# A change to a kernel

A Trainium2 kernel in Tile for eight cores. Each change is traced through the code before it is run; then its result is given, and at the end why.

## The inputs

From the reference program:

~~~python
D_MODEL = 1024
BATCH = 1
SEQ = 1024
DEPTH = 1
GRID_W = 64
CTX_LEN = 256
MLSTM_HEADS = 8
MLSTM_DH = 128
MLSTM_W = MLSTM_HEADS * MLSTM_DH
MLSTM_CHUNK = 64
GLA_HEADS = 4
GLA_DK_HEAD = 128
GLA_DV_HEAD = 256
GLA_DK = GLA_HEADS * GLA_DK_HEAD
GLA_DV = GLA_HEADS * GLA_DV_HEAD
GLA_RANK = 16
GLA_TAU = 16.0
GLA_CHUNK = 16
D_FF = 2816
ALPHA = (2.0 * DEPTH) ** 0.25
BETA = (8.0 * DEPTH) ** -0.25
EPS = 1e-5
SPLITS = (MLSTM_W, MLSTM_W, MLSTM_W, MLSTM_W, 4 * MLSTM_HEADS, GLA_DK, GLA_DK, GLA_DV, GLA_DV, 2 * GLA_RANK, D_MODEL, D_MODEL)
N_IN = sum(SPLITS)
kernel_name = 'hybrid_mlstm_gla_convglu_prefix'
_first_inputs = setup_float32
_narrow_inputs = setup_float32
~~~

The reference program's inputs, by name, type and shape, before any split over the cores:

~~~text
x: bfloat16 [1, 1024, 1024]
c: bfloat16 [1, 1024]
ctx: bfloat16 [1, 256, 1024]
c_ctx: bfloat16 [1024]
w_mod: bfloat16 [1, 1024, 6144]
b_mod: bfloat16 [1, 6144]
w_in: bfloat16 [1, 1024, 9280]
b_in: bfloat16 [1, 9280]
conv_qk: bfloat16 [1, 3, 2048]
gla_gate_w_fwd: bfloat16 [1, 16, 512]
gla_gate_b_fwd: bfloat16 [1, 512]
gla_gate_w_bwd: bfloat16 [1, 16, 512]
gla_gate_b_bwd: bfloat16 [1, 512]
mlstm_norm_g: bfloat16 [1, 1024]
gla_norm_g: bfloat16 [1, 1024]
w_branch_mlstm: bfloat16 [1, 1024, 1024]
w_branch_gla: bfloat16 [1, 1024, 1024]
w_out: bfloat16 [1, 1024, 1024]
ln1_g: bfloat16 [1, 1024]
ln1_b: bfloat16 [1, 1024]
w_up: bfloat16 [1, 1024, 5632]
b_up: bfloat16 [1, 5632]
ffn_conv_w: bfloat16 [1, 3, 3, 2816]
ffn_conv_b: bfloat16 [1, 2816]
w_down: bfloat16 [1, 2816, 1024]
b_down: bfloat16 [1, 1024]
ln2_g: bfloat16 [1, 1024]
ln2_b: bfloat16 [1, 1024]
~~~

## The kernel

This version passes the check below. Parts that the changes do not touch are left out, as marked.

~~~python
import numpy as np
import ml_dtypes
import concourse.bass as bass
from concourse import mybir
from concourse.libnrt import PhysicalAddress, get_dma_mask_from_physical, logical_to_physical_core_id
BF = mybir.dt.bfloat16
F32 = mybir.dt.float32
U8 = mybir.dt.uint8
U16 = mybir.dt.uint16
AF = mybir.ActivationFunctionType
OP = mybir.AluOpType
ALL = [list(range(8))]
ALPHA = 2.0 ** 0.25
EPS = 1e-5
BFNP = ml_dtypes.bfloat16
def input_shard_spec():
    return {}
def _tables():
    eye = np.eye(128, dtype=np.float32)
    rev = eye[::-1].copy()
    s = np.arange(128)[:, None]
    t = np.arange(128)[None, :]
# ... lines 23 to 48 left out
def kernel(tc, ins, outs):
# ... lines 50 to 54 left out
    V, S, G, T, D = nc.vector, nc.scalar, nc.gpsimd, nc.tensor, nc.sync
# ... lines 56 to 62 left out
    dm_d = nc.inline_tensor(dm_np, name="t_dm")
    why = "the index is below 8"
    def lim(v, hi):
        return nc.s_assert_within(v, 0, hi, skip_runtime_bounds_check_because=why)
    pid = D.partition_id()
    dr = D.snap(pid & 1)
# ... lines 69 to 72 left out
    vpid = V.partition_id()
    vdr = V.snap(vpid & 1)
    spid = S.partition_id()
    sdr = S.snap(spid & 1)
    NEUTRAL = (AF.Copy, AF.Identity, AF.Square, AF.Abs)
    ep = {"pre": None, "cur": []}
    nosync = mybir.DependencyInfo(mybir.DependencyClass.NoSync, mybir.DependencyReason.DATA)
    def after(a, b):
        tc.add_manual_dep(a.ins, b.ins.name, nosync, reason="order")
    def epoch(name):
        p = S.preload_act_table_set(name)
        for i in ep["cur"]:
            after(p, i)
        if ep["pre"] is not None:
            after(p, ep["pre"])
        ep["pre"], ep["cur"] = p, []
    def act(out, in_, func, **kw):
        i = S.activation(out=out, in_=in_, func=func, **kw)
        if func not in NEUTRAL:
            after(i, ep["pre"])
            ep["cur"].append(i)
        return i
    from contextlib import ExitStack
    with ExitStack() as es:
        keep = es.enter_context(tc.sbuf_pool(name="keep", bufs=1))
        pp = es.enter_context(tc.psum_pool(name="pp", bufs=1))
        cnt = [0]
        BUFS = {"A": 3, "M": 3, "B": 2}
        stream = ["any"]
        def bank(shape, dt=F32):
            cnt[0] += 1
            t = stream[0] if stream[0] != "any" else "AMBAMBAM"[cnt[0] % 8]
            return pp.tile(shape, dt, tag=t, bufs=BUFS[t], name=f"bank{cnt[0]}")
        def tl(pool, shape, dt, name, **kw):
            return pool.tile(shape, dt, name=name, **kw)
        ph1 = ExitStack()
        p1 = ph1.enter_context(tc.sbuf_pool(name="p1", bufs=1))
        def x2(shape, name, dt=BF):
            return tl(p1, shape, dt, name, tag="xc", bufs=11)
        def w4(shape, name, dt=F32):
            return tl(p1, shape, dt, name, tag="w4", bufs=2)
        def w2(shape, name):
            return tl(p1, shape, BF, name, tag="w2", bufs=6)
        def scr(shape, name):
            return tl(p1, shape, F32, name, tag="scr", bufs=1)
        def chunked(src, n0, n):
            return src[:, n0:n0 + n].rearrange("(k p) n -> p k n", p=128) if isinstance(n0, int) else src[:, bass.ds(n0, n)].rearrange("(k p) n -> p k n", p=128)
        epoch("exp_and_others")
        crows = tl(keep, [16, 128], BF, "crows")
        D.dma_start(out=crows[0:8, :], in_=ins["c"][0, :].rearrange("(k p) -> k p", p=128))
        D.dma_start(out=crows[8:16, :], in_=ins["c_ctx"][:].rearrange("(k p) -> k p", p=128))
# ... lines 124 to 126 left out
        D.dma_start(out=bmr[:], in_=ins["b_mod"][0, :].rearrange("(g h p) -> g h p", h=8, p=128)[:, bass.ds(pid, 1), :].rearrange("g h p -> g (h p)"))
# ... lines 128 to 131 left out
        D.dma_start(out=cb[:, 0:2, :].rearrange("p a f -> p (a f)"), in_=cb_d[:, 0:256])
        ident, jrev = cb[:, 0, :], cb[:, 1, :]
        rmat = tl(keep, [128, 128], BF, "rmat")
        D.dma_start(out=rmat[:], in_=r2_d[bass.ds(dr, 1), :, :].rearrange("a p f -> (a p) f"))
        NV = 420
# ... lines 137 to 140 left out
        D.dma_start(out=wv[:, :, 0:256], in_=chunked(w_in[0], hh * 256 + 5152, 256))
        D.dma_start(out=wv[:, :, 256:384], in_=chunked(w_in[0], pid * 128 + 2048, 128))
        D.dma_start(out=wg32[:], in_=chunked(w_in[0], 4096, 32))
        D.dma_start(out=wv[:, :, 388:420], in_=chunked(w_in[0], 7200, 32))
        for t, o, n, st in ((bg32, 0, 32, 4096), (bv, 0, 256, hh * 256 + 5152), (bv, 256, 128, pid * 128 + 2048), (bv, 388, 32, 7200)):
# ... lines 146 to 157 left out
        D.dma_start(out=gw[0:16, :], in_=ins["gla_gate_w_fwd"][0, :, bass.ds(hh * 128, 128)])
        D.dma_start(out=gw[16:32, :], in_=ins["gla_gate_w_bwd"][0, :, bass.ds(hh * 128, 128)])
        D.dma_start(out=gw[32:33, :], in_=ins["gla_gate_b_fwd"][0:1, bass.ds(hh * 128, 128)])
        D.dma_start(out=gw[33:34, :], in_=ins["gla_gate_b_bwd"][0:1, bass.ds(hh * 128, 128)])
        dmask = tl(p1, [34, 2], F32, "dmask")
        D.dma_start(out=dmask[:], in_=dm_d[bass.ds(dr, 1), :, :].rearrange("a p f -> (a p) f"))
        cf = tl(p1, [128, 3, 128], F32, "cf")
        D.dma_start(out=cf[:].rearrange("p a f -> p (a f)"), in_=cf_d[:, :])
        wqg, wkg = w2([128, 8, 128], "wqg"), w2([128, 8, 128], "wkg")
        for j, wt in ((1, wkg), (0, wqg)):
            D.dma_start(out=wt[:], in_=chunked(w_in[0], hh * 128 + 4128 + 512 * j, 128))
        wq, wk = w2([128, 8, 128], "wq"), w2([128, 8, 128], "wk")
        for j, wt in ((1, wk), (0, wq)):
            D.dma_start(out=wt[:], in_=chunked(w_in[0], pid * 128 + 1024 * j, 128))
        xown = tl(keep, [128, 1024], BF, "xown")
        D.dma_start(out=xown[:], in_=ins["x"][0, bass.ds(pid * 128, 128), :])
# ... lines 174 to 177 left out
        wo = x2([128, 8, 128], "wo")
        def wfull(src, name):
            r = []
            for hf in range(2):
                w = tl(keep, [128, 8, 512], BF, f"{name}{hf}", tag="wst", bufs=5)
                D.dma_start(out=w[:], in_=src[:, hf * 512:(hf + 1) * 512].rearrange("(k p) n -> p k n", p=128))
                r.append(w)
            return r
        D.dma_start(out=wo[:], in_=chunked(w_in[0], pid * 128 + 3072, 128))
# ... lines 187 to 190 left out
        V.scalar_tensor_tensor(out=cs[:, 1, :], in0=cs[:, 0, :], scalar=1.0, in1=crows[:], op0=OP.add, op1=OP.mult)
        csb = tl(keep, [16, 128], BF, "csb")
        V.tensor_scalar(out=csb[:], in0=cs[:, 1, :], scalar1=0.5, scalar2=None, op0=OP.mult)
        ps = bank([128, 2, 8])
        T.matmul(ps[:].rearrange("p a b -> p (a b)"), lhsT=csb[:], rhs=cb[0:16, 0, 0:16], start=True, stop=True)
        sc_t = tl(keep, [128, 2, 8], BF, "sc_t")
        V.tensor_copy(out=sc_t[:], in_=ps[:])
        V.tensor_copy(out=scb[:], in_=sc_t[:, 0, :].rearrange("p (k a) -> p k a", a=1).to_broadcast([128, 8, 128]))
        col = tl(keep, [128, 16], F32, "col")
        ps = bank([128, 6])
        T.matmul(ps[:], lhsT=bmr[:], rhs=cb[0:6, 0, 0:6], start=True, stop=True)
        V.tensor_copy(out=col[:, 0:6], in_=ps[:])
        ps = bank([128, 2, 2])
# ... lines 204 to 207 left out
        V.tensor_scalar(out=mod_my[:, 0, :], in0=ps[:, 0, :], scalar1=col[:, 0:1], scalar2=None, op0=OP.add)
        V.tensor_scalar(out=mod_my[:, 1, :], in0=ps[:, 1, :], scalar1=col[:, 1:2], scalar2=1.0, op0=OP.add, op1=OP.add)
        mod1 = tl(p1, [128, 8, 4], F32, "mod1")
        with tc.collective(replica_groups=ALL, shared_outs=[mod1[:]], sems=1) as cc:
            inc = cc.remote_dma_broadcast_einops(mod1[:], mod_my[:].rearrange("p a b -> p (a b)"), remote_sem=cc.sems[0], repeat="R p f -> S p R f")
            cc.wait_inc(cc.sems[0], inc, acquire=[mod1[:]])
            trig = [i for i in nc.cur_bb.bb.instructions if i.engine == mybir.EngineType.Pool][-1]
        rowf = tl(keep, [12, 384], BF, "rowf")
# ... lines 216 to 243 left out
        gmod = tl(keep, [128, 8, 260], BF, "gmod")
        recv_g = tl(keep, [128, 8, 256], BF, "recv_g")
        recv_m = tl(keep, [128, 8, 128], BF, "recv_m")
        cx = ExitStack()
        cc = cx.enter_context(tc.collective(replica_groups=ALL, shared_outs=[pv[:], pkq[:], gmod[:], recv_g[:], recv_m[:]], sems=4))
# ... lines 249 to 252 left out
        ut = tl(keep, [128, 8, 1280], BF, "ut", tag="ut")
        def transpose8(src, ident_):
            r = []
            for hf in range(2):
                ps = bank([128, 4, 128])
                for i in range(4):
                    k = hf * 4 + i
                    T.matmul(ps[:, i, :], lhsT=src[:, k * 128:(k + 1) * 128], rhs=ident_, start=True, stop=True)
                r.append(ps)
            return r
        AFF = {1: (0, 256, 1), 5: (256, 512, 0), 9: (768, 512, 0)}
# ... lines 264 to 279 left out
        vm = tl(p1, [128, 10, 130], BF, "vm")
        graw = tl(p1, [128, 10, 36], F32, "graw")
        rb = tl(p1, [128, 10, 32], BF, "rb")
        G.memset(vm[:, :, 128:130], 1.0)
        def v_chunk(c):
            o = 0 if c < 6 else 256
            ps = bank([128, NV])
            for k in range(8):
                T.matmul(ps[:, o:NV], lhsT=ut[:, k, c * 128:(c + 1) * 128], rhs=wv[:, k, o:NV], start=(k == 0), stop=(k == 7))
            V.tensor_tensor(out=graw[:, c, :], in0=ps[:, 384:420], in1=bv[:, 384:420], op=OP.add)
            V.tensor_tensor(out=vm[:, c, 0:128], in0=ps[:, 256:384], in1=bv[:, 256:384], op=OP.add)
            if c < 6:
                V.tensor_tensor(out=vg[:, c, :], in0=ps[:, 0:256], in1=bv[:, 0:256], op=OP.add)
        for c in range(6):
            v_chunk(c)
        ps = bank([128, 10])
        T.matmul(ps[:], lhsT=rowa[:], rhs=cb[0:16, 0, 6:16], start=True, stop=True)
        V.tensor_copy(out=col[:, 6:16], in_=ps[:])
        stream[0] = "B"
        qg = tl(p1, [128, 1024], BF, "qg", tag="qg")
        kg = tl(p1, [128, 1280], BF, "kg")
        for wt, dst, j, rng in ((wkg, kg, 1, ((0, 256, 0), (256, 512, 256))), (wqg, qg, 0, ((256, 512, 0),))):
# ... lines 302 to 306 left out
        for arm in tc.SwitchCoreId([mybir.EngineType.Pool], n=128):
# ... lines 308 to 311 left out
            for dst, src in ((pv[:], vg[:, 2:6, :]), (pkq[:, 0, :], kg[:, 256:768]), (pkq[:, 1, :], qg[:, 0:512])):
                cc.remote_dma(dst, src, remote_sem=cc.sems[3], pid=pa.pnc, routing_id=pa.rid, dma_engine_mask=mask)
            cc.wait_inc(cc.sems[3], 3 * get_dma_mask_from_physical(to, mine).bit_count(), acquire=[pv[:], pkq[:]])
        stream[0] = "any"
        for c in range(6, 10):
# ... lines 317 to 320 left out
        G.tensor_copy(out=kg[:, 768:1280], in_=pkq[:, 0, ::-1])
        G.tensor_copy(out=qg[:, 512:1024], in_=pkq[:, 1, ::-1])
        stream[0] = "A"
# ... lines 324 to 326 left out
        V.tensor_scalar(out=gws[:], in0=gw[:], scalar1=dmask[:, 0:1], scalar2=None, op0=OP.mult)
# ... lines 328 to 341 left out
        stream[0] = "M"
# ... lines 343 to 355 left out
        P = 64
# ... lines 357 to 362 left out
        V.tensor_tensor_scan(out=fl[:], data0=ones[0:P, :], data1=lf[:], initial=0.0, op0=OP.mult, op1=OP.subtract)
        al = tl(p1, [P, 128], F32, "al")
        V.tensor_tensor(out=al[:], in0=gps[0][0:P, :], in1=fl[:], op=OP.subtract)
        cm = tl(p1, [P, 128], F32, "cm")
        V.tensor_tensor_scan(out=cm[:], data0=ones[0:P, :], data1=al[:], initial=-1e30, op0=OP.mult, op1=OP.max)
        ps = bank([128, 1])
        T.matmul(ps[0:P, :], lhsT=ltri[0:P, 0:P], rhs=fl[:, 127:128], start=True, stop=True)
        pcol = tl(p1, [P, 4], F32, "pcol")
        V.tensor_copy(out=pcol[:, 0:1], in_=ps[0:P, :])
        V.tensor_tensor(out=pcol[:, 1:2], in0=cm[:, 127:128], in1=pcol[:, 0:1], op=OP.subtract)
        ps = bank([1, 64])
# ... lines 374 to 377 left out
        V.tensor_tensor_scan(out=mr[:, 0, :], data0=mr[:, 3, :], data1=ps[:], initial=-1e30, op0=OP.add, op1=OP.max)
        V.tensor_scalar(out=mr[:, 0, :], in0=mr[:, 0, :], scalar1=0.0, scalar2=None, op0=OP.max)
        V.tensor_copy(out=mr[:, 1, 1:10], in_=mr[:, 0, 0:9])
        V.tensor_copy(out=mr[:, 1, 33:42], in_=mr[:, 0, 32:41])
        V.tensor_tensor(out=mr[:, 2, :], in0=mr[:, 0, :], in1=mr[:, 1, :], op=OP.subtract)
        ps = bank([128, 2])
        T.matmul(ps[0:P, 0:1], lhsT=mr[:, 1, :], rhs=ones[0:1, 0:1], start=True, stop=True)
        T.matmul(ps[0:P, 1:2], lhsT=mr[:, 2, :], rhs=ones[0:1, 0:1], start=True, stop=True)
        V.tensor_copy(out=pcol[:, 2:4], in_=ps[0:P, 0:2])
        bcol = tl(p1, [P, 1], F32, "bcol")
        V.tensor_tensor(out=bcol[:], in0=pcol[:, 0:1], in1=pcol[:, 2:3], op=OP.add)
        ps = bank([128, 64])
# ... lines 390 to 394 left out
        kw = tl(p1, [P, 128], F32, "kw")
# ... lines 396 to 401 left out
        V.tensor_scalar(out=kw[:], in0=ap_[:], scalar1=pcol[:, 3:4], scalar2=None, op0=OP.subtract)
        ps = bank([128, 3, 64])
# ... lines 404 to 413 left out
        V.tensor_copy(out=dhl[0:P, :], in_=dd[:])
        V.tensor_tensor(out=dlo[:], in0=dd[:], in1=dhl[0:P, :], op=OP.subtract)
        V.tensor_copy(out=dhl[64:128, :], in_=dlo[:])
        ahl = tl(p1, [128, 128], BF, "ahl")
        V.tensor_scalar(out=ahl[0:P, :], in0=ap_[:], scalar1=-1.0, scalar2=None, op0=OP.mult)
        V.scalar_tensor_tensor(out=dlo[:], in0=ap_[:], scalar=-1.0, in1=ahl[0:P, :], op0=OP.mult, op1=OP.subtract)
        V.tensor_copy(out=ahl[64:128, :], in_=dlo[:])
# ... lines 421 to 467 left out
        kst = w2([128, 10, 128], "kst")
        def ks_transpose(cs):
            ps = bank([128, 4, 128])
            n = len(cs)
            for i, c in enumerate(cs):
                T.matmul(ps[:, i, :], lhsT=ks[:, c, :], rhs=ident, start=True, stop=True)
            act(kst[:, cs[0]:cs[0] + n, :], ps[:, 0:n, :], AF.Copy)
        def gstate(c):
            ps = bank([128, 256])
            T.matmul(ps[:], lhsT=kst[:, c, :], rhs=vg[:, c, :], start=True, stop=True)
            if c == 0:
                V.tensor_copy(out=sgf[:], in_=ps[:])
            else:
                V.scalar_tensor_tensor(out=sgf[:], in0=sgf[:], scalar=gdec[:, c:c + 1], in1=ps[:], op0=OP.mult, op1=OP.add)
            if c == 0:
                return None
            sb = tl(p1, [128, 256], BF, "sgb", bufs=3)
            G.tensor_copy(out=sb[:], in_=sgf[:])
            return sb
# ... lines 487 to 489 left out
        for grp in range(2):
# ... lines 491 to 535 left out
            for i in range(4):
# ... lines 537 to 545 left out
                if c < 9:
                    sb = gstate(c)
        cc.wait_inc(cc.sems[0], cinc[0], acquire=[gmod[:]])
        cinc.append(cc.remote_dma_broadcast_einops(recv_g[:], stage_g[:], remote_sem=cc.sems[1], rearrange="R p S f -> S p R f"))
        stream[0] = "M"
# ... lines 551 to 625 left out
        side, late = [], {}
        def sides():
            for i in range(3):
                wt = (w_z, w_ga, late.get("gb"))[i]
# ... lines 630 to 656 left out
        gen = sides()
        def fill(n):
            for _ in range(n):
                next(gen, None)
        orders = [list(range(10)), [1, 0] + list(range(9, 1, -1))]
        sfs = [tl(p1, [128, 129], F32, f"sf{d}") for d in range(2)]
        for idx in range(9):
            for d in range(2):
# ... lines 665 to 671 left out
                if idx >= 1:
                    sb = sball[:, d * 8 + idx - 1, :]
                    G.tensor_copy(out=sb[:, 0:129], in_=sf[:])
                    states[d][orders[d][idx + 1]] = sb
            fill(1)
        qs_ = []
        for d in range(2):
            q = x2([128, 1024], f"qs{d}")
            for hf in range(2):
                sl = slice(hf * 512, hf * 512 + 512)
                G.tensor_tensor(out=q[:, sl], in0=qt[:, sl], in1=wbs[d][:, sl], op=OP.mult)
            qs_.append(q)
        pts = [x2([128, 8, 128], f"pt{d}") for d in range(2)]
        for hf in range(2):
            ps = bank([128, 4, 128])
            for i in range(4):
                j = hf * 4 + i
                T.matmul(ps[:, i, :], lhsT=kt[:, 256 + j * 128:384 + j * 128], rhs=qt[:, j * 128:(j + 1) * 128], start=True, stop=True)
            for d in range(2):
                V.tensor_tensor(out=pts[d][:, hf * 4:hf * 4 + 4, :], in0=ps[:], in1=es_[d][:, hf * 4:hf * 4 + 4, :], op=OP.mult)
        cc.wait_inc(cc.sems[1], cinc[1], acquire=[recv_g[:]])
        stage_m = tl(p1, [128, 8, 128], BF, "stage_m", tag="qg")
        hs = w4([128, 8, 128], "hs")
        mv = tl(p1, [128, 8, 2], F32, "mv")
        mh = tl(p1, [128, 8], F32, "mh")
        V.memset(mh[:], -0.5)
        rs = tl(p1, [128, 2, 8], F32, "rs")
        xg = x2([128, 1024], "xg")
        def gla_norm():
            was, stream[0] = stream[0], "A"
            mh1 = late["mh1"] = tl(keep, [128, 4], F32, "mh1")
            V.memset(mh1[:], -0.5)
            gsum = []
            for hf in range(2):
                ps = bank([128, 2, 256])
                T.matmul(ps[:], lhsT=ident, rhs=recv_g[:, 4 * hf:4 * hf + 4:2, :], start=True, stop=False)
                T.matmul(ps[:], lhsT=jrev, rhs=recv_g[:, 4 * hf + 1:4 * hf + 4:2, :], start=False, stop=True)
                gsum.append(ps)
            ss = tl(keep, [128, 4], F32, "ss")
            sq = tl(keep, [128, 256], BF, "sq")
            for h in range(4):
                act(sq[:], gsum[h // 2][:, h % 2, :], AF.Square, accum_out=ss[:, h:h + 1])
            V.tensor_scalar(out=ss[:], in0=ss[:], scalar1=1.0 / 256.0, scalar2=EPS, op0=OP.mult, op1=OP.add)
            G.tensor_tensor(out=ss[:], in0=ss[:], in1=mh1[:], op=OP.pow)
            for h in range(4):
                o = xg[:, h * 256:(h + 1) * 256]
                if h % 2:
                    V.tensor_scalar(out=o, in0=gsum[h // 2][:, h % 2, :], scalar1=ss[:, h:h + 1], scalar2=None, op0=OP.mult)
                else:
                    act(o, gsum[h // 2][:, h % 2, :], AF.Copy, scale=ss[:, h:h + 1])
            stream[0] = was
        gla_norm()
        stream[0] = "A"
        gzt = side[0]
        xgt = x2([128, 8, 128], "xgt")
        for hf, ps in enumerate(transpose8(xg, ident)):
            V.tensor_tensor(out=xgt[:, hf * 4:hf * 4 + 4, :], in0=ps[:], in1=gzt[:, hf * 4:hf * 4 + 4, :], op=OP.mult)
        stream[0] = "M"
        for hf in range(2):
            for j in range(hf * 4, hf * 4 + 4):
                c = 2 + j
                ps = bank([128, 2, 256])
                for d in range(2):
                    T.matmul(ps[:, d, 0:129], lhsT=pts[d][:, j, :], rhs=vm[:, c, 0:129], start=True, stop=False)
                    T.matmul(ps[:, d, 0:129], lhsT=qs_[d][:, j * 128:(j + 1) * 128], rhs=states[d][c][:, 0:129], start=False, stop=True)
                rd = tl(p1, [128, 2], F32, "rd", bufs=3)
                act(rd[:], ps[:, :, 128], AF.Abs)
                V.tensor_tensor(out=rd[:], in0=rd[:], in1=em2[:, j, :], op=OP.max)
                V.reciprocal(out=rd[:], in_=rd[:])
                th = tl(p1, [128, 128], F32, "th", bufs=2)
                act(th[:], ps[:, 0, 0:128], AF.Copy, scale=rd[:, 0:1])
                V.scalar_tensor_tensor(out=hs[:, j, :], in0=ps[:, 1, 0:128], scalar=rd[:, 1:2], in1=th[:], op0=OP.mult, op1=OP.add)
                st = tl(p1, [128, 6], F32, "bst", bufs=3)
                V.bn_stats(out=st[:], in_=hs[:, j, :])
                V.bn_aggr(out=mv[:, j, :], in_=st[:])
                fill(1)
            r4s = rs[:, 0, hf * 4:hf * 4 + 4]
            V.tensor_scalar(out=r4s, in0=mv[:, hf * 4:hf * 4 + 4, 1], scalar1=EPS, scalar2=None, op0=OP.add)
            G.tensor_tensor(out=r4s, in0=r4s, in1=mh[:, 0:4], op=OP.pow)
            V.scalar_tensor_tensor(out=rs[:, 1, hf * 4:hf * 4 + 4], in0=mv[:, hf * 4:hf * 4 + 4, 0], scalar=-1.0, in1=r4s, op0=OP.mult, op1=OP.mult)
        for j in range(8):
            t1 = tl(p1, [128, 128], BF, "hn", bufs=2)
            if j in (5, 7):
                V.tensor_scalar(out=t1[:], in0=hs[:, j, :], scalar1=rs[:, 0, j:j + 1], scalar2=rs[:, 1, j:j + 1], op0=OP.mult, op1=OP.add)
            else:
                act(t1[:], hs[:, j, :], AF.Identity, scale=rs[:, 0, j:j + 1], bias=rs[:, 1, j:j + 1])
            ps = bank([128, 128])
            T.matmul(ps[:], lhsT=t1[:], rhs=ident, start=True, stop=True)
            last_m = V.tensor_tensor(out=stage_m[:, bass.ds(slots[j], 1), :].rearrange("p a f -> p (a f)"), in0=ps[:], in1=ogt[:, j * 128:(j + 1) * 128], op=OP.mult)
            fill(1)
        cinc.append(cc.remote_dma_broadcast_einops(recv_m[:], stage_m[:], remote_sem=cc.sems[2], rearrange="R p S f -> S p R f"))
        fill(99)
        gzt, tga, tgb = side
        w_bg, w_bm = late["bg"], late["bm"]
        cc.wait_inc(cc.sems[2], cinc[2], acquire=[recv_m[:]])
        cx.close()
        gmc2 = tl(keep, [128, 8, 2], F32, "gmc2")
        V.tensor_tensor(out=gmc2[:], in0=gmod[:, :, 256:258], in1=gmod[:, :, 258:260], op=OP.add)
        us = tl(keep, [128, 8], F32, "us")
        ub = tl(keep, [128, 8], F32, "ub")
        V.tensor_tensor(out=us[:], in0=colb[:, 34:42], in1=gmc2[:, :, 1], op=OP.mult)
        V.tensor_tensor(out=ub[:], in0=colb[:, 42:50], in1=gmc2[:, :, 1], op=OP.mult)
        V.tensor_tensor(out=ub[:], in0=ub[:], in1=gmc2[:, :, 0], op=OP.add)
        w_o2 = []
        for hf in range(2):
            w = tl(p1, [128, 8, 512], BF, "w_o20", tag="w8") if hf == 0 else tl(keep, [128, 8, 512], BF, "w_o21", tag="wst", bufs=5)
            D.dma_start(out=w[:], in_=ins["w_out"][0, :, hf * 512:hf * 512 + 512].rearrange("(k p) n -> p k n", p=128))
            w_o2.append(w)
            for k in range(0, 8, 2):
                w4d = w[:, k:k + 2, :].rearrange("p k (a f) -> p k a f", f=128)
                i = V.tensor_tensor(out=w4d, in0=w4d, in1=gmod[:, hf * 4:hf * 4 + 4, 0:128].rearrange("p (o a) f -> p o a f", o=1).to_broadcast([128, 2, 4, 128]), op=OP.mult)
                after(i, last_m)
        stream[0] = "A"
        mh1 = late["mh1"]
        mixg = x2([128, 8, 128], "mixg")
        mixt = x2([128, 8, 128], "mixt")
        def wproj(wt, hf, rhs):
            ps = bank([128, 4, 128])
            for b in range(4):
                for k in range(8):
                    T.matmul(ps[:, b, :], lhsT=wt[hf][:, k, b * 128:(b + 1) * 128], rhs=rhs(k), start=(k == 0), stop=(k == 7))
            return ps
        for hf in range(2):
            ps = wproj(w_bg, hf, lambda k: xgt[:, k, :])
            hs_ = slice(hf * 4, hf * 4 + 4)
            V.scalar_tensor_tensor(out=mixg[:, hs_, :], in0=tgb[:, hs_, :], scalar=1.0, in1=ps[:], op0=OP.add, op1=OP.mult)
        for hf in range(2):
            ps = wproj(w_bm, hf, lambda k: recv_m[:, k, ::-1] if k % 2 else recv_m[:, k, :])
            hs_ = slice(hf * 4, hf * 4 + 4)
            t1 = tl(p1, [128, 4, 128], BF, "mth", tag="oth", bufs=2)
            V.scalar_tensor_tensor(out=t1[:], in0=tga[:, hs_, :], scalar=1.0, in1=ps[:], op0=OP.add, op1=OP.mult)
            V.tensor_tensor(out=mixt[:, hs_, :], in0=t1[:], in1=mixg[:, hs_, :], op=OP.add)
        stream[0] = "any"
        UP = ((0, 32), (32, 32), (64, 64))
        u2a = tl(keep, [128, 2, 8, 256], BF, "u2a", tag="wst", bufs=5)
        u2b = tl(keep, [128, 8, 512], BF, "u2b", tag="wst", bufs=5)
        u2 = [u2a[:, 0, :, :], u2a[:, 1, :, :], u2b[:]]
        cx = ExitStack()
        cu = cx.enter_context(tc.collective(replica_groups=ALL, shared_outs=u2, sems=3))
        incs = []
        lst1 = tl(keep, [128, 2, 6], F32, "lst1")
        mv1 = tl(keep, [128, 4], F32, "mv1")
        pso = [bank([128, 512]) for hf in range(2)]
        for hf in range(2):
            T.matmul(pso[hf][:], lhsT=ident, rhs=xown[:, hf * 512:hf * 512 + 512], start=True, stop=False)
        for k0 in range(0, 8, 4):
            for hf in range(2):
                for k in range(k0, k0 + 4):
                    T.matmul(pso[hf][:], lhsT=mixt[:, k, :], rhs=w_o2[hf][:, k, :], start=False, stop=(k == 7))
        for hf in range(2):
            V.bn_stats(out=lst1[:, hf, :], in_=pso[hf][:])
        V.bn_aggr(out=mv1[:, 0:2], in_=lst1[:].rearrange("p a f -> p (a f)"))
        V.tensor_scalar(out=mv1[:, 2:3], in0=mv1[:, 1:2], scalar1=EPS / ALPHA ** 2, scalar2=None, op0=OP.add)
        G.tensor_tensor(out=mv1[:, 3:4], in0=mv1[:, 2:3], in1=mh1[:, 0:1], op=OP.pow)
        V.scalar_tensor_tensor(out=mv1[:, 2:3], in0=mv1[:, 0:1], scalar=-1.0, in1=mv1[:, 3:4], op0=OP.mult, op1=OP.mult)
        xh1 = tl(keep, [128, 1024], BF, "xh1", tag="uo")
        act(xh1[:, 0:512], pso[0][:], AF.Identity, scale=mv1[:, 3:4], bias=mv1[:, 2:3])
        V.tensor_scalar(out=xh1[:, 512:1024], in0=pso[1][:], scalar1=mv1[:, 3:4], scalar2=mv1[:, 2:3], op0=OP.mult, op1=OP.add)
        u2mt = tl(keep, [128, 2, 8, 64], BF, "u2mt", tag="side0")
        u2f = u2mt[:].rearrange("p i k t -> p (i k t)")
        u2m = [u2f[:, 8 * o:8 * o + 8 * n].rearrange("p (k t) -> p k t", k=8) for o, n in UP]
        xps = transpose8(xh1, ident)
        for i, (t0, n) in enumerate(UP):
            for k in range(8):
                o = u2m[i][:, k, :]
                src = xps[k // 4][:, k % 4, t0:t0 + n]
                if k >= 4:
                    ep["cur"].append(act(o, src, AF.Identity, scale=us[:, k:k + 1], bias=ub[:, k:k + 1]))
                else:
                    last_u = V.tensor_scalar(out=o, in0=src, scalar1=us[:, k:k + 1], scalar2=ub[:, k:k + 1], op0=OP.mult, op1=OP.add)
            incs.append(cu.remote_dma_broadcast_einops(u2[i], u2m[i].rearrange("p k t -> p (k t)"), remote_sem=cu.sems[i], repeat="R p f -> S p R f"))
        for _ in range(11):
            ps = bank([128, 512])
            T.matmul(ps[:], lhsT=ident, rhs=xh1[:, 512:1024], start=True, stop=True)
        for i in range(3):
            cu.wait_inc(cu.sems[i], incs[i], acquire=[u2[i]])
        cx.close()
        epoch("gelu_apprx_tanh_and_others")
        wfn = tl(keep, [128, 8 * 704 + 3072], BF, "wfn", tag="ut")
        wup = wfn[:, 0:5632].rearrange("p (k i n) -> p k i n", k=8, i=2)
        wdn = wfn[:, 5632:8704].rearrange("p (a n) -> p a n", a=3)
        for i in range(2):
            D.dma_start(out=wup[:, :, i, :], in_=chunked(ins["w_up"][0], pid * 352 + 2816 * i, 352))
        D.dma_start(out=wdn[:, 0:2, :], in_=ins["w_down"][0, bass.ds(pid * 352, 256), :].rearrange("(a p) n -> p a n", p=128))
        D.dma_start(out=wdn[0:96, 2, :], in_=ins["w_down"][0, bass.ds(pid * 352 + 256, 96), :])
        lnr = tl(keep, [128, 4, 1024], BF, "lnr", tag="wst", bufs=5)
        for i, n in enumerate(("ln1_g", "ln1_b", "ln2_g", "ln2_b")):
            D.dma_start(out=lnr[:, i, :], in_=ins[n][0:1, :].to_broadcast([128, 1024]))
        MT = (128, 128, 96)
        colf = tl(keep, [128, 3, 12], F32, "colf")
# ... lines 862 to 871 left out
        ph1.close()
        p2 = es.enter_context(tc.sbuf_pool(name="p2", bufs=1, reuse_waits="tile"))
        bdn = tl(p2, [128, 1024], BF, "bdn")
        G.dma_start(out=bdn[:], in_=ins["b_down"][0:1, :].to_broadcast([128, 1024]))
# ... lines 876 to 889 left out
        EARLY = ((3, 4, 5), (0, 1, 2, 6, 7, 8))
        LATE = (((), ()), ((0, 1, 2), ()), ((0, 1, 2, 6, 7, 8), (3, 4, 5)))
        accb = [tl(p2, [128, 2, 8, 64], BF, f"accb{m}") for m in range(3)]
        def tapview(m, par, tap):
            dy, dx = tap // 3, tap % 3
            return gpad[m][0:MT[m], par + dy:min(par + dy + 16, 18):2, dx:dx + 64]
        def up(ps, i, gv, m):
            t0, n = UP[i]
            t0 = 0 if i == 2 else t0
            for k in range(8):
                T.matmul(ps[0:MT[m], :, t0:t0 + n], lhsT=wup[:, k, gv, m * 128:m * 128 + MT[m]],
                         rhs=u2[i][:, :, k * n:(k + 1) * n], start=(k == 0), stop=(k == 7))
        accs = {}
        def conv_dve(m, par, taps, first, last):
            n = MT[m]
            if first:
# ... lines 906 to 915 left out
        for i, gv, m in [(i, gv, m) for i in range(2) for gv in range(2) for m in range(3)]:
# ... lines 917 to 935 left out
            if gv == 0:
                for par in range(2):
                    taps = (EARLY if i == 0 else LATE[m])[par]
                    if taps and i == 1 and m == 2 and par == 1:
                        acc = accs[m, par][0:n, :, :]
                        for tap in taps:
# ... lines 942 to 944 left out
                            o_ = accb[m][0:n, par, :, :] if tap == taps[-1] else acc
                            G.tensor_tensor(out=o_, in0=acc, in1=t1[0:n, :, :], op=OP.add)
                    elif taps:
                        conv_dve(m, par, taps, i == 0, i == 1 or not LATE[m][par])
        actv = [tl(p2, [128, 16, 64], BF, f"actv{m}") for m in range(3)]
        for m in range(3):
            n = MT[m]
            for par in range(2):
                rest = [t for t in range(9) if t not in EARLY[par] + LATE[m][par]]
                ge = tl(p2, [128, 8, 64], BF, "ge", bufs=3)
                src = accb[m][0:n, par, :, :]
                if rest:
                    ps = bank([128, 8, 64])
                    for j, tap in enumerate(rest):
                        T.matmul(ps[0:n, :, :], lhsT=dg[0:n, 9 * m + tap, 0:n], rhs=tapview(m, par, tap), start=(j == 0), stop=False)
                    T.matmul(ps[0:n, :, :], lhsT=ident[0:n, 0:n], rhs=src, start=False, stop=True)
                    src = ps[0:n, :, :]
                act(ge[0:n, :, :], src, AF.Gelu_apprx_tanh, bias=colf[0:n, m, 9:10])
                V.tensor_tensor(out=actv[m][0:n, par:16:2, :], in0=ge[0:n, :, :], in1=val[m][0:n, par:16:2, :], op=OP.mult)
        hb = tl(p2, [128, 1024], F32, "hb")
        t1 = tl(p2, [128, 1024], F32, "hbt")
        for hf in range(2):
            sl = slice(hf * 512, hf * 512 + 512)
            V.tensor_tensor(out=t1[:, sl], in0=xh1[:, sl], in1=lnr[:, 0, sl], op=OP.mult)
        V.tensor_tensor(out=t1[:], in0=t1[:], in1=lnr[:, 1, :], op=OP.add)
        V.tensor_tensor(out=hb[:].rearrange("p (a f) -> p a f", f=128), in0=g2v, in1=bdn[:].rearrange("p (a f) -> p a f", f=128), op=OP.mult)
        V.scalar_tensor_tensor(out=hb[:], in0=t1[:], scalar=ALPHA, in1=hb[:], op0=OP.mult, op1=OP.add)
        st = tl(p2, [128, 3, 6], F32, "lst")
        h2 = tl(p2, [128, 1024], F32, "h2")
        PC = ((0, 512), (512, 256), (768, 256))
        part = [tl(p2, [128, 8, n], BF, f"part{i}") for i, (o, n) in enumerate(PC)]
        for pi, (o, w) in enumerate(PC):
            for r in range(8):
# ... lines 978 to 983 left out
                else:
                    act(part[pi][:, r, :], ps[:], AF.Copy)
            incs.append(ct.remote_dma_broadcast_einops(rcv[pi][:], part[pi][:], remote_sem=ct.sems[pi], rearrange="R p S f -> S p R f"))
        for pi, (o, w) in enumerate(PC):
            ct.wait_inc(ct.sems[pi], incs[pi], acquire=[rcv[pi][:]])
            ps = bank([128, w])
            for r in range(8):
# ... lines 991 to 1005 left out
        for arm in tc.SwitchCoreId([mybir.EngineType.Pool], n=128):
# ... lines 1007 to 1013 left out
            if rank == 0:
                total = sum(get_dma_mask_from_physical(p, to[0]).bit_count() for p in to)
                for q in range(2):
                    ct.wait_inc(ct.sems[3 + q], total, acquire=[every[q][:]])
        for q in range(2):
            D.dma_start(out=out[0, :, q * 512:(q + 1) * 512].rearrange("(r p) f -> p r f", p=128), in_=every[q][:])
        cx.close()
~~~

## The check

Each version is built for the chip and then run in the instruction-level simulator with its race detector on. The run must end, and the outputs must be finite and agree with the reference within bounds. A version can fail by a data race, a semaphore race, a deadlock, NaN or inf, wrong values, a read of memory that it has not written, or a refusal by the build. The simulator fills memory that was never written with NaN and refuses most reads of bytes that still belong to an earlier tile. Tile gives a tile its slot at its first write; tiles of one tag take their slots in the order in which the code first writes them, while other ready work may be reordered; a deadlock over slots is found when the kernel is built.

## Change 1, to the kernel above

~~~diff
--- before.py
+++ after.py
@@ -79,6 +79,28 @@
     nosync = mybir.DependencyInfo(mybir.DependencyClass.NoSync, mybir.DependencyReason.DATA)
     def after(a, b):
         tc.add_manual_dep(a.ins, b.ins.name, nosync, reason="order")
+    class InOrder:
+        engines = []
+        def __init__(self, eng):
+            self.eng, self.on, self.last = eng, False, None
+            InOrder.engines.append(self)
+        def __getattr__(self, name):
+            f = getattr(self.eng, name)
+            if name not in ("matmul", "activation", "tensor_tensor", "tensor_scalar", "scalar_tensor_tensor", "tensor_copy", "reciprocal", "bn_stats", "bn_aggr"):
+                return f
+            def call(*args, **kw):
+                i = f(*args, **kw)
+                if self.on:
+                    if self.last is not None:
+                        after(i, self.last)
+                    self.last = i
+                return i
+            return call
+    def in_order(on):
+        for e in InOrder.engines:
+            e.on, e.last = on, None
+    InOrder.engines = []
+    V, S, G, T = InOrder(nc.vector), InOrder(nc.scalar), InOrder(nc.gpsimd), InOrder(nc.tensor)
     def epoch(name):
         p = S.preload_act_table_set(name)
         for i in ep["cur"]:
@@ -695,76 +717,146 @@
         mv = tl(p1, [128, 8, 2], F32, "mv")
         mh = tl(p1, [128, 8], F32, "mh")
         V.memset(mh[:], -0.5)
+        mh1 = tl(keep, [128, 4], F32, "mh1")
+        V.memset(mh1[:], -0.5)
         rs = tl(p1, [128, 2, 8], F32, "rs")
         xg = x2([128, 1024], "xg")
-        def gla_norm():
-            was, stream[0] = stream[0], "A"
-            mh1 = late["mh1"] = tl(keep, [128, 4], F32, "mh1")
-            V.memset(mh1[:], -0.5)
-            gsum = []
+        xgt = x2([128, 8, 128], "xgt")
+        hps, ths = {}, {}
+        def main_a(j0):
+            stream[0] = "M"
+            for j in (j0, j0 + 1):
+                c = 2 + j
+                ps = hps[j] = bank([128, 2, 256])
+                for d in range(2):
+                    T.matmul(ps[:, d, 0:129], lhsT=pts[d][:, j, :], rhs=vm[:, c, 0:129], start=True, stop=False)
+                    T.matmul(ps[:, d, 0:129], lhsT=qs_[d][:, j * 128:(j + 1) * 128], rhs=states[d][c][:, 0:129], start=False, stop=True)
+            rd = ths[j0] = tl(p1, [128, 2, 2], F32, "rd", bufs=3)
+            for j in (j0, j0 + 1):
+                act(rd[:, j - j0, :], hps[j][:, :, 128], AF.Abs)
+            V.tensor_tensor(out=rd[:], in0=rd[:], in1=em2[:, j0:j0 + 2, :], op=OP.max)
+            V.reciprocal(out=rd[:], in_=rd[:])
+        def main_b(j0):
+            rd = ths[j0]
+            for j in (j0, j0 + 1):
+                th = tl(p1, [128, 128], F32, "th", bufs=2)
+                act(th[:], hps[j][:, 0, 0:128], AF.Copy, scale=rd[:, j - j0, 0:1])
+                V.scalar_tensor_tensor(out=hs[:, j, :], in0=hps[j][:, 1, 0:128], scalar=rd[:, j - j0, 1:2], in1=th[:], op0=OP.mult, op1=OP.add)
+                st = tl(p1, [128, 6], F32, "bst", bufs=3)
+                V.bn_stats(out=st[:], in_=hs[:, j, :])
+                V.bn_aggr(out=mv[:, j, :], in_=st[:])
+        def rstd(hf):
+            r4s = rs[:, 0, hf * 4:hf * 4 + 4]
+            V.tensor_scalar(out=r4s, in0=mv[:, hf * 4:hf * 4 + 4, 1], scalar1=EPS, scalar2=None, op0=OP.add)
+            G.tensor_tensor(out=r4s, in0=r4s, in1=mh[:, 0:4], op=OP.pow)
+        def shift(hf):
+            V.scalar_tensor_tensor(out=rs[:, 1, hf * 4:hf * 4 + 4], in0=mv[:, hf * 4:hf * 4 + 4, 0], scalar=-1.0, in1=rs[:, 0, hf * 4:hf * 4 + 4], op0=OP.mult, op1=OP.mult)
+        hns = {}
+        def norm(j, on_v):
+            t1 = hns[j] = tl(p1, [128, 128], BF, "hn", bufs=2)
+            if on_v:
+                V.tensor_scalar(out=t1[:], in0=hs[:, j, :], scalar1=rs[:, 0, j:j + 1], scalar2=rs[:, 1, j:j + 1], op0=OP.mult, op1=OP.add)
+            else:
+                act(t1[:], hs[:, j, :], AF.Identity, scale=rs[:, 0, j:j + 1], bias=rs[:, 1, j:j + 1])
+        def stage(j):
+            stream[0] = "M"
+            ps = bank([128, 128])
+            T.matmul(ps[:], lhsT=hns[j][:], rhs=ident, start=True, stop=True)
+            return V.tensor_tensor(out=stage_m[:, bass.ds(slots[j], 1), :].rearrange("p a f -> p (a f)"), in0=ps[:], in1=ogt[:, j * 128:(j + 1) * 128], op=OP.mult)
+        gsum = []
+        def gla_sum():
+            stream[0] = "A"
             for hf in range(2):
                 ps = bank([128, 2, 256])
                 T.matmul(ps[:], lhsT=ident, rhs=recv_g[:, 4 * hf:4 * hf + 4:2, :], start=True, stop=False)
                 T.matmul(ps[:], lhsT=jrev, rhs=recv_g[:, 4 * hf + 1:4 * hf + 4:2, :], start=False, stop=True)
                 gsum.append(ps)
-            ss = tl(keep, [128, 4], F32, "ss")
-            sq = tl(keep, [128, 256], BF, "sq")
-            for h in range(4):
-                act(sq[:], gsum[h // 2][:, h % 2, :], AF.Square, accum_out=ss[:, h:h + 1])
+        ss = tl(keep, [128, 4], F32, "ss")
+        sq = tl(keep, [128, 256], BF, "sq")
+        def gla_square(h):
+            act(sq[:], gsum[h // 2][:, h % 2, :], AF.Square, accum_out=ss[:, h:h + 1])
+        def gla_rstd():
             V.tensor_scalar(out=ss[:], in0=ss[:], scalar1=1.0 / 256.0, scalar2=EPS, op0=OP.mult, op1=OP.add)
             G.tensor_tensor(out=ss[:], in0=ss[:], in1=mh1[:], op=OP.pow)
-            for h in range(4):
-                o = xg[:, h * 256:(h + 1) * 256]
-                if h % 2:
-                    V.tensor_scalar(out=o, in0=gsum[h // 2][:, h % 2, :], scalar1=ss[:, h:h + 1], scalar2=None, op0=OP.mult)
-                else:
-                    act(o, gsum[h // 2][:, h % 2, :], AF.Copy, scale=ss[:, h:h + 1])
-            stream[0] = was
-        gla_norm()
+        def gla_scale(h):
+            o = xg[:, h * 256:(h + 1) * 256]
+            if h % 2:
+                V.tensor_scalar(out=o, in0=gsum[h // 2][:, h % 2, :], scalar1=ss[:, h:h + 1], scalar2=None, op0=OP.mult)
+            else:
+                act(o, gsum[h // 2][:, h % 2, :], AF.Copy, scale=ss[:, h:h + 1])
+        in_order(True)
+        main_a(0)
+        fill(1)
+        main_a(2)
+        main_b(0)
+        fill(1)
+        main_a(4)
+        main_b(2)
+        rstd(0)
+        fill(1)
+        main_a(6)
+        main_b(4)
+        shift(0)
+        gla_sum()
+        main_b(6)
+        rstd(1)
+        norm(0, False)
+        norm(1, False)
+        last_m = stage(0)
+        norm(2, False)
+        stage(1)
+        norm(3, False)
+        stage(2)
+        stage(3)
+        gla_square(0)
+        gla_square(1)
+        shift(1)
+        fill(1)
+        norm(5, True)
+        norm(4, False)
+        stage(5)
+        norm(6, False)
+        norm(7, True)
+        stage(4)
+        stage(7)
+        last_m = stage(6)
+        cinc.append(cc.remote_dma_broadcast_einops(recv_m[:], stage_m[:], remote_sem=cc.sems[2], rearrange="R p S f -> S p R f"))
+        gla_square(2)
+        gla_square(3)
+        gla_rstd()
+        fill(2)
+        for h in range(4):
+            gla_scale(h)
+        fill(1)
         stream[0] = "A"
-        gzt = side[0]
-        xgt = x2([128, 8, 128], "xgt")
         for hf, ps in enumerate(transpose8(xg, ident)):
-            V.tensor_tensor(out=xgt[:, hf * 4:hf * 4 + 4, :], in0=ps[:], in1=gzt[:, hf * 4:hf * 4 + 4, :], op=OP.mult)
-        stream[0] = "M"
-        for hf in range(2):
-            for j in range(hf * 4, hf * 4 + 4):
-                c = 2 + j
-                ps = bank([128, 2, 256])
-                for d in range(2):
-                    T.matmul(ps[:, d, 0:129], lhsT=pts[d][:, j, :], rhs=vm[:, c, 0:129], start=True, stop=False)
-                    T.matmul(ps[:, d, 0:129], lhsT=qs_[d][:, j * 128:(j + 1) * 128], rhs=states[d][c][:, 0:129], start=False, stop=True)
-                rd = tl(p1, [128, 2], F32, "rd", bufs=3)
-                act(rd[:], ps[:, :, 128], AF.Abs)
-                V.tensor_tensor(out=rd[:], in0=rd[:], in1=em2[:, j, :], op=OP.max)
-                V.reciprocal(out=rd[:], in_=rd[:])
-                th = tl(p1, [128, 128], F32, "th", bufs=2)
-                act(th[:], ps[:, 0, 0:128], AF.Copy, scale=rd[:, 0:1])
-                V.scalar_tensor_tensor(out=hs[:, j, :], in0=ps[:, 1, 0:128], scalar=rd[:, 1:2], in1=th[:], op0=OP.mult, op1=OP.add)
-                st = tl(p1, [128, 6], F32, "bst", bufs=3)
-                V.bn_stats(out=st[:], in_=hs[:, j, :])
-                V.bn_aggr(out=mv[:, j, :], in_=st[:])
-                fill(1)
-            r4s = rs[:, 0, hf * 4:hf * 4 + 4]
-            V.tensor_scalar(out=r4s, in0=mv[:, hf * 4:hf * 4 + 4, 1], scalar1=EPS, scalar2=None, op0=OP.add)
-            G.tensor_tensor(out=r4s, in0=r4s, in1=mh[:, 0:4], op=OP.pow)
-            V.scalar_tensor_tensor(out=rs[:, 1, hf * 4:hf * 4 + 4], in0=mv[:, hf * 4:hf * 4 + 4, 0], scalar=-1.0, in1=r4s, op0=OP.mult, op1=OP.mult)
-        for j in range(8):
-            t1 = tl(p1, [128, 128], BF, "hn", bufs=2)
-            if j in (5, 7):
-                V.tensor_scalar(out=t1[:], in0=hs[:, j, :], scalar1=rs[:, 0, j:j + 1], scalar2=rs[:, 1, j:j + 1], op0=OP.mult, op1=OP.add)
-            else:
-                act(t1[:], hs[:, j, :], AF.Identity, scale=rs[:, 0, j:j + 1], bias=rs[:, 1, j:j + 1])
-            ps = bank([128, 128])
-            T.matmul(ps[:], lhsT=t1[:], rhs=ident, start=True, stop=True)
-            last_m = V.tensor_tensor(out=stage_m[:, bass.ds(slots[j], 1), :].rearrange("p a f -> p (a f)"), in0=ps[:], in1=ogt[:, j * 128:(j + 1) * 128], op=OP.mult)
-            fill(1)
-        cinc.append(cc.remote_dma_broadcast_einops(recv_m[:], stage_m[:], remote_sem=cc.sems[2], rearrange="R p S f -> S p R f"))
+            V.tensor_tensor(out=xgt[:, hf * 4:hf * 4 + 4, :], in0=ps[:], in1=side[0][:, hf * 4:hf * 4 + 4, :], op=OP.mult)
         fill(99)
         gzt, tga, tgb = side
         w_bg, w_bm = late["bg"], late["bm"]
-        cc.wait_inc(cc.sems[2], cinc[2], acquire=[recv_m[:]])
-        cx.close()
+        mixg = x2([128, 8, 128], "mixg")
+        mixt = x2([128, 8, 128], "mixt")
+        w_o2 = []
+        for hf in range(2):
+            w = tl(p1, [128, 8, 512], BF, "w_o20", tag="w8") if hf == 0 else tl(keep, [128, 8, 512], BF, "w_o21", tag="wst", bufs=5)
+            D.dma_start(out=w[:], in_=ins["w_out"][0, :, hf * 512:hf * 512 + 512].rearrange("(k p) n -> p k n", p=128))
+            w_o2.append(w)
+        def prescale(hf):
+            for k in range(0, 8, 2):
+                w4d = w_o2[hf][:, k:k + 2, :].rearrange("p k (a f) -> p k a f", f=128)
+                V.tensor_tensor(out=w4d, in0=w4d, in1=gmod[:, hf * 4:hf * 4 + 4, 0:128].rearrange("p (o a) f -> p o a f", o=1).to_broadcast([128, 2, 4, 128]), op=OP.mult)
+        def wproj(wt, hf, rhs):
+            ps = bank([128, 4, 128])
+            for b in range(4):
+                for k in range(8):
+                    T.matmul(ps[:, b, :], lhsT=wt[hf][:, k, b * 128:(b + 1) * 128], rhs=rhs(k), start=(k == 0), stop=(k == 7))
+            return ps
+        stream[0] = "A"
+        prescale(0)
+        for hf in range(2):
+            ps = wproj(w_bg, hf, lambda k: xgt[:, k, :])
+            hs_ = slice(hf * 4, hf * 4 + 4)
+            V.scalar_tensor_tensor(out=mixg[:, hs_, :], in0=tgb[:, hs_, :], scalar=1.0, in1=ps[:], op0=OP.add, op1=OP.mult)
         gmc2 = tl(keep, [128, 8, 2], F32, "gmc2")
         V.tensor_tensor(out=gmc2[:], in0=gmod[:, :, 256:258], in1=gmod[:, :, 258:260], op=OP.add)
         us = tl(keep, [128, 8], F32, "us")
@@ -772,29 +864,9 @@
         V.tensor_tensor(out=us[:], in0=colb[:, 34:42], in1=gmc2[:, :, 1], op=OP.mult)
         V.tensor_tensor(out=ub[:], in0=colb[:, 42:50], in1=gmc2[:, :, 1], op=OP.mult)
         V.tensor_tensor(out=ub[:], in0=ub[:], in1=gmc2[:, :, 0], op=OP.add)
-        w_o2 = []
-        for hf in range(2):
-            w = tl(p1, [128, 8, 512], BF, "w_o20", tag="w8") if hf == 0 else tl(keep, [128, 8, 512], BF, "w_o21", tag="wst", bufs=5)
-            D.dma_start(out=w[:], in_=ins["w_out"][0, :, hf * 512:hf * 512 + 512].rearrange("(k p) n -> p k n", p=128))
-            w_o2.append(w)
-            for k in range(0, 8, 2):
-                w4d = w[:, k:k + 2, :].rearrange("p k (a f) -> p k a f", f=128)
-                i = V.tensor_tensor(out=w4d, in0=w4d, in1=gmod[:, hf * 4:hf * 4 + 4, 0:128].rearrange("p (o a) f -> p o a f", o=1).to_broadcast([128, 2, 4, 128]), op=OP.mult)
-                after(i, last_m)
-        stream[0] = "A"
-        mh1 = late["mh1"]
-        mixg = x2([128, 8, 128], "mixg")
-        mixt = x2([128, 8, 128], "mixt")
-        def wproj(wt, hf, rhs):
-            ps = bank([128, 4, 128])
-            for b in range(4):
-                for k in range(8):
-                    T.matmul(ps[:, b, :], lhsT=wt[hf][:, k, b * 128:(b + 1) * 128], rhs=rhs(k), start=(k == 0), stop=(k == 7))
-            return ps
-        for hf in range(2):
-            ps = wproj(w_bg, hf, lambda k: xgt[:, k, :])
-            hs_ = slice(hf * 4, hf * 4 + 4)
-            V.scalar_tensor_tensor(out=mixg[:, hs_, :], in0=tgb[:, hs_, :], scalar=1.0, in1=ps[:], op0=OP.add, op1=OP.mult)
+        prescale(1)
+        cc.wait_inc(cc.sems[2], cinc[2], acquire=[recv_m[:]])
+        cx.close()
         for hf in range(2):
             ps = wproj(w_bm, hf, lambda k: recv_m[:, k, ::-1] if k % 2 else recv_m[:, k, :])
             hs_ = slice(hf * 4, hf * 4 + 4)
@@ -840,6 +912,7 @@
                 else:
                     last_u = V.tensor_scalar(out=o, in0=src, scalar1=us[:, k:k + 1], scalar2=ub[:, k:k + 1], op0=OP.mult, op1=OP.add)
             incs.append(cu.remote_dma_broadcast_einops(u2[i], u2m[i].rearrange("p k t -> p (k t)"), remote_sem=cu.sems[i], repeat="R p f -> S p R f"))
+        in_order(False)
         for _ in range(11):
             ps = bank([128, 512])
             T.matmul(ps[:], lhsT=ident, rhs=xh1[:, 512:1024], start=True, stop=True)
@@ -965,7 +1038,8 @@
         t1 = tl(p2, [128, 1024], F32, "hbt")
         for hf in range(2):
             sl = slice(hf * 512, hf * 512 + 512)
-            V.tensor_tensor(out=t1[:, sl], in0=xh1[:, sl], in1=lnr[:, 0, sl], op=OP.mult)
+            i = V.tensor_tensor(out=t1[:, sl], in0=xh1[:, sl], in1=lnr[:, 0, sl], op=OP.mult)
+            after(i, last_u)
         V.tensor_tensor(out=t1[:], in0=t1[:], in1=lnr[:, 1, :], op=OP.add)
         V.tensor_tensor(out=hb[:].rearrange("p (a f) -> p a f", f=128), in0=g2v, in1=bdn[:].rearrange("p (a f) -> p a f", f=128), op=OP.mult)
         V.scalar_tensor_tensor(out=hb[:], in0=t1[:], scalar=ALPHA, in1=hb[:], op0=OP.mult, op1=OP.add)
~~~

### Trace

1. The diff, hunk by hunk.
 - Wrapper: `class InOrder` wraps the vector, scalar, gpsimd and tensor engines. Nine named calls are chained by `after(i, self.last)` while `on` is true. `V, S, G, T` are rebound.
 - Head section: `mh1` moves out of `gla_norm`, `xgt` is allocated earlier, the loop over `j` is split into `main_a`, `main_b`, `rstd`, `shift`, `norm` and `stage`, and `gla_norm` into the `gla_*` helpers. Tags touched: "M" (3 PSUM banks), "A" (3), "rd" (3, now [128,2,2]), "th" (2), "bst" (3), "hn" (2), "xc" (11).
 - Schedule: `in_order(True)`, then a hand-written sequence, with the send of `recv_m` inside it.
 - `w_o2`, its prescale and the `w_bg` projection move before the wait on `cc.sems[2]`; the `after(i, last_m)` edges go away.
 - `in_order(False)` follows the `u2` sends.
 - In the tail, two `tensor_tensor` calls get `after(i, last_u)`.

2. The wrapper. `__getattr__` runs only for names not found on the object, so `matmul` and `activation` reach it, while `eng`, `on` and `last` are instance attributes. The `InOrder` objects are created after `InOrder.engines = []`, so the list holds exactly four. `act` calls `S.activation(...)` through the enclosing function's `S`, and that name is rebound before any call, so activations are chained too, neutral functions included. What does the edge mean? `after(a, b)` is used as `after(i, ep["pre"])` for an activation that must follow its table load, so the first argument follows the second. `after(i, self.last)` therefore puts each new call behind the previous one on that engine. Between `in_order(True)` and `in_order(False)`, each engine's chained calls are in code order.

3. New operand shapes. `rd` is [128,2,2] and `em2[:, j0:j0 + 2, :]` is [128,2,2] (the old code used `em2[:, j, :]` against [128,2]). `act(rd[:, j - j0, :], hps[j][:, :, 128], AF.Abs)` writes two elements from two. `scale=rd[:, j - j0, 0:1]` is a [128,1] pointer. All legal, and written before being read.

4. PSUM slots in the schedule, first trip. `BUFS = {"A": 3, "M": 3, "B": 2}` totals 8 banks, all of PSUM's 8 per partition. `bank([128, 2, 256])` in F32 is 2 KiB, one bank. `main_a` sets `stream[0] = "M"` on entry, so its tiles carry tag "M" whatever `fill` did in between.
 - `main_a(0)`: hps[0] takes M slot 0 and hps[1] slot 1 (at best, if every M slot is free).
 - `fill(1)`: its body is left out; it may use banks, which could only leave fewer M slots.
 - `main_a(2)`: hps[2] takes M slot 2. hps[3] is the fourth M tile and needs a slot back.

5. Who frees a slot for hps[3]? A tile is released after all its accessors. Those of hps[0] are four matmuls, `act(rd[:, 0, :], hps[0][:, :, 128], AF.Abs)` in `main_a(0)`, and in `main_b(0)` both `act(th[:], hps[j][:, 0, 0:128], AF.Copy, ...)` and the `V.scalar_tensor_tensor` reading `hps[j][:, 1, 0:128]`. hps[1] is likewise last read in `main_b(0)`, and hps[2] in `main_b(2)`. So no slot can come back before `main_b(0)` has run its Copy for j=0. The code calls `main_a(2)` before `main_b(0)`.

6. Can `main_b(0)` run early anyway, as reordering would have allowed? Scalar calls in code order after `main_a(0)`: Abs j=2, Abs j=3 (both in `main_a(2)`), then Copy j=0, Copy j=1 (in `main_b(0)`). A `fill(1)` may add others but cannot alter the order of these. Each is chained behind the one before.
 - Abs j=3 reads hps[3], so it needs the matmuls of hps[3].
 - The matmuls of hps[3] are its first write and need an M slot.
 - The M slot needs hps[0] released, which needs Copy j=0.
 - Copy j=0 is chained behind Abs j=3.
 This is a closed cycle. The vector engine closes it a second time: `V.tensor_tensor(out=rd[:] ...)` of `main_a(2)` needs Abs j=3, and the `scalar_tensor_tensor` of j=0, also an accessor of hps[0], is chained behind it.

7. Correction check: could an edge be missing? Between calls `last` is reset only by `in_order`, which is called once with True before `main_a(0)` and with False after the u2 sends. `activation` and `tensor_tensor` are in the list of names. Could a different slot serve hps[3]? Tags "A" and "B" are separate, and `BUFS["M"]` is not changed by the diff. The old loop held one pair-tile per `j`, with all its readers in the same trip, so three slots sufficed; the new one keeps four live. The cycle stands, independent of timing or of the omitted `sides`.

8. The "hn" tag, out-of-order stages. The order is norm 5, 4, stage 5, norm 6, 7, stage 4, 7, 6. Norm 6 takes the slot of hn 5, freed by stage 5's matmul. Norm 7 takes that of hn 4, freed by stage 4's matmul, written later in code. Does that cycle? Norm 7 is on the vector engine, and stage 4's matmul is chained behind stage 5's matmul on the tensor engine, needing only hn 4 and an M slot released by earlier stages; none of these waits on norm 7. No cycle here.

9. "A" banks: `gla_sum` holds two from before `main_b(6)` until `gla_scale`. Squares 0 and 1 read them before the send, 2 and 3 after; whether the `fill` bodies take A banks is in omitted lines. `transpose8(xg, ident)` comes after `gla_scale`, and by then the two are released in code order.

10. Moved reads. `gmod` is acquired by `cc.wait_inc(cc.sems[0], ...)` well before, so `prescale` ahead of `cx.close()` still reads received bytes. `recv_m` is read only after `cc.wait_inc(cc.sems[2], ...)`, which now sits just before its projection. `mh1` is memset once before `gla_rstd`, and the LN1 pow uses the same name. `last_u` in the tail edge is assigned in the u2 loop for k < 4.

11. Weighing. The slot cycle on tag "M" in step 6 comes first in the schedule and holds on every ordering: four live tiles over three slots, with the freeing reads chained behind the read that needs the fourth. Nothing found in the later hunks fails before it. The forecast is that scheduling cannot give hps[3] a slot and the build reports a deadlock.

Verdict before the run: it deadlocks (chance of passing: 3 in 100).

### Result

The version deadlocked.

~~~text
concourse.bass_interp.DeadlockException: Deadlock detected!
Tile w_bg1_2271 (needed by I-2272, InstDMACopy from kernel.py::205) is waiting for a slot of tag 'wst' of pool 'keep' (bufs=5); all of that tag's slots are held by w_bg0_2269, w_ga0_189, w_ga1_191, w_gb0_1974, w_gb1_1976.
Tile bank156_2061 (needed by I-2062, InstMatmult from kernel.py::92) is waiting for a slot of tag 'M' of pool 'pp' (bufs=3); all of that tag's slots are held by bank153_2032, bank154_2037, bank155_2056.
If the tiles on a line above must be live at the same time, raise bufs= for their tag or give some of them another tag.
Core 0, ins I-2063, InstMatmult from kernel.py::92 deadlocked waiting for instruction I-2062, InstMatmult from kernel.py::92 to start in instruction I-2063
Core 0, ins I-2064, InstMatmult from kernel.py::92 deadlocked waiting for instruction I-2063, InstMatmult from kernel.py::92 to start in instruction I-2064
Core 0, ins I-2072, InstActivation from kernel.py::92 deadlocked waiting for instruction I-2068, InstAc
~~~

## Trying a fix

Steps 4 to 6 found this cycle: bank156 is hps[3], while bank153, bank154 and bank155 are hps[0] to hps[2] on tag 'M'. The 'wst' line likely follows from stalled w_ga readers. The fourth live tile needs another tag; 'A' has room and keeps the interleaving.

~~~diff
--- before.py
+++ after.py
@@ -728,5 +728,7 @@
             for j in (j0, j0 + 1):
                 c = 2 + j
+                stream[0] = "A" if j % 4 == 3 else "M"
                 ps = hps[j] = bank([128, 2, 256])
+                stream[0] = "M"
                 for d in range(2):
                     T.matmul(ps[:, d, 0:129], lhsT=pts[d][:, j, :], rhs=vm[:, c, 0:129], start=True, stop=False)
~~~

Tag 'M' now carries hps 0, 1, 2, 4, 5, 6, at most three live, and 'A' carries hps[3] and hps[7]. With the two gsum tiles 'A' reaches three; a gsum tile that must wait is freed by main_b(6), which needs nothing from it. The risk is the left-out body of sides: it may hold 'A' or 'wst' slots across a chained call, a second fault the first would have hidden. A pass is more likely than not. Chance of passing: 73 in 100.

The patched version passed the check.

The run confirms the slot cycle on tag 'M' and that `hn` passes with its two slots. It does not show whether the bodies of `sides` share 'A', and the patched version was not run on a chip. The patch cures the fault for the check: every chained call keeps its order, one 'A' slot is given up during two pairs, and the same line mends `hps[5]`, since `hps[3]` no longer holds an 'M' slot, and `hps[7]`. The try's reading of the 'wst' line guessed at left-out lines.

## Why change 1 failed

A slot comes back only after every accessor of its tile, and `after(i, self.last)` makes an engine's code order binding. An opening half that needs a slot therefore cannot be written before the closing half that frees it when the closing half's freeing calls are chained behind calls that need the opening half's tile. In the earlier kernel each trip's readers followed their own tile in the code, and no such edges existed, so three slots of "M" were enough.

On a chip. The build stops while the instructions are being ordered, so no program exists and nothing reaches a chip.

The trace in hindsight. Steps 5 and 6 decided it and hold. The bank numbers settle step 4's doubt over the first `fill(1)`: they run from 153 to 156 without a gap, so the left-out generator called `bank` nowhere between `hps[0]` and `hps[3]`. The passing run bears out step 8, since the patched version keeps `bufs=2` for "hn". Step 9 left the `fill` bodies open, and the pass shows only that they do not deadlock. The trace did not reach two later meetings of the same fault. At `hps[5]`, `hps[2]` to `hps[4]` would fill "M" before `main_b(2)` frees any, and at `hps[7]`, `hps[4]` to `hps[6]` would fill it before `main_b(4)` frees any.

To carry over. When a change chains each engine's instructions in code order and splits a loop into an opening and a closing half, count the tiles of each tag opened before the first closing half, and compare that count with the tag's `bufs`. Repeat the count at each later opening half, with the tiles that are still open at that point included.
